# A change to a kernel

A Trainium2 kernel in raw Bass. Each change is traced through the code before it is run; then its result is given, and at the end why.

## The inputs

From the reference program:

~~~python
D_MODEL = 1024
BATCH = 1
SEQ = 512
DEPTH = 2
DEC_BATCH = 8
DEC_SEQ = 1
PAST_LEN = 512
PAGE_SIZE = 128
N_MIXERS = 2
N_HEADS = 16
HEAD_DIM = D_MODEL // N_HEADS
D_FF = 2816
CONV_WIDTH = 31
D_PLE = 256
Q_BLOCK = 128
RMS_EPS = 1e-6
LN_EPS = 1e-5
LOGIT_BIAS_INIT = -7.0
N_ATTN_LAYERS = (DEPTH + 1) // 2
N_CONV_LAYERS = DEPTH // 2
kernel_name = "stickbreaking_conformer_macaron_step"
~~~

The reference program's inputs, by name, type and shape:

~~~text
x_prompt: float32 [1, 512, 1024]
x_sample: float32 [8, 1, 1024]
cache_k: float32 [1, 40, 128, 16, 64]
cache_v: float32 [1, 40, 128, 16, 64]
state_conv: float32 [1, 8, 30, 1024]
page_table: int32 [8, 4]
p_prompt: float32 [2, 1, 512, 256]
p_sample: float32 [2, 8, 1, 256]
norm_ffn1: float32 [2, 1024]
ffn1_wg: float32 [2, 1024, 2816]
ffn1_wu: float32 [2, 1024, 2816]
ffn1_wd: float32 [2, 2816, 1024]
norm_mix: float32 [2, 1024]
attn_w_qkv: float32 [1, 1024, 3072]
attn_q_norm: float32 [1, 64]
attn_k_norm: float32 [1, 64]
attn_logit_bias: float32 [1, 16]
attn_w_o: float32 [1, 1024, 1024]
conv_w_in: float32 [1, 1024, 2048]
conv_w_dw: float32 [1, 31, 1024]
conv_b_dw: float32 [1, 1024]
conv_ln_g: float32 [1, 1024]
conv_ln_b: float32 [1, 1024]
conv_w_out: float32 [1, 1024, 1024]
norm_ffn2: float32 [2, 1024]
ffn2_wg: float32 [2, 1024, 2816]
ffn2_wu: float32 [2, 1024, 2816]
ffn2_wd: float32 [2, 2816, 1024]
norm_ple: float32 [2, 1024]
ple_w_gate: float32 [2, 1024, 1024]
ple_w_proj: float32 [2, 256, 1024]
~~~

## The kernel

This version passes the check below. Parts that the changes do not touch are left out, as marked.

~~~python
from collections import namedtuple
from contextlib import ExitStack
import concourse.bass as bass
from concourse import mybir
F32 = mybir.dt.float32
F32R = mybir.dt.float32r
BF16 = mybir.dt.bfloat16
I32 = mybir.dt.int32
ACT = mybir.ActivationFunctionType
ALU = mybir.AluOpType
AX = mybir.AxisListType
ds = bass.ds
P = 128
D = 1024
KD = D // P
# ... lines 16 to 21 left out
T = TP + NS
HALF = T // 2
# ... lines 24 to 39 left out
BLK = KD // 2 * P
# ... lines 41 to 52 left out
def build(nc, io):
    ctx = ExitStack()
    with ctx:
        def sb(name, shape, dt=F32):
            return ctx.enter_context(nc.sbuf_tensor(name, shape, dt))
        def sem(name):
            return ctx.enter_context(nc.semaphore(name))
        x = sb("x", [P, KD, T])
        w_raw = sb("w_raw", [P, 2, SLAB])
        w_hi = sb("w_hi", [P, 2, KD * P], F32R)
        w_lo = sb("w_lo", [P, 2, KD * P], F32R)
# ... lines 64 to 86 left out
        def phase_memory(start, *specs):
            with ExitStack() as stack:
                if start:
                    stack.enter_context(nc.sbuf_tensor(f"before_{specs[0][0]}", [P, start // 4], F32))
                return [stack.enter_context(nc.sbuf_tensor(n, s, d)) for n, s, d in specs]
# ... lines 92 to 96 left out
        s_act2, wx_hi, s_sum = phase_memory(
            R1, ("s_act2", [P, 2, T], F32), ("wx_hi", [P, 3, BLK], F32R), ("s_sum", [P, 4, BLK], F32))
        wx_lo, wd_hi, wd_lo = phase_memory(
            2 * T * 4 + 7 * BLK * 4, ("wx_lo", [P, 3, BLK], F32R), ("wd_hi", [P, KD * P], F32R), ("wd_lo", [P, KD * P], F32R))
        a_hi, a_lo = phase_memory(RA, ("a_hi", [P, FP, T], F32R), ("a_lo", [P, FP, T], F32R))
        h7_hi, h7_lo, w_raw1, tap4, ident4, diag_made = phase_memory(
            RH, ("h7_hi", [P, 4, 7, HALF], F32R), ("h7_lo", [P, 4, 7, HALF], F32R), ("w_raw1", [P, 8 * HALF], F32),
# ... lines 104 to 112 left out
        y, mean_4, diag4, st_rows, st = phase_memory(
            RH, ("y", [P, KD, T], F32), ("mean_4", [P, T], F32), ("diag4", [P, KD, 4, GROUPS, Q], F32),
            ("st_rows", [4 * PAD, 2, D], F32), ("st", [P, KD, NS, PAD], F32))
# ... lines 116 to 120 left out
        ps = ctx.enter_context(nc.psum_tensor("ps", [P, 4, 2, 512], F32))
# ... lines 122 to 137 left out
        def halves(ap):
            return ap.rearrange("p (b n) -> p b n", b=2)
        def slot(s):
            return ps[:, s, :, 0:HALF]
# ... lines 142 to 146 left out
        slab_used = sem("slab_used")
        evac = sem("evac")
        raw_in = [[sem(f"raw_in{c}{n}") for n in range(2)] for c in range(2)]
        s_sum_ok = sem("s_sum_ok")
        part_hi = sem("part_hi")
        part_lo = sem("part_lo")
        part_mm = sem("part_mm")
        kept_ok = sem("kept_ok")
        block_ok = sem("block_ok")
# ... lines 156 to 162 left out
        h_sum_ok = sem("h_sum_ok")
        h7_hi_ok = sem("h7_hi_ok")
        h7_lo_ok = sem("h7_lo_ok")
# ... lines 166 to 201 left out
        for layer in range(2):
            for name in (("load",) if layer == 0 else ()) + ("up1", "down1", "mix", "mixout", "up2", "down2", "ple"):
# ... lines 204 to 207 left out
                if name[:2] == "up":
# ... lines 209 to 238 left out
        def split_hi(act, n, half, j, cols=KD * P):
            act.wait_ge(slab_in[j], 16 * half + 16)
            if not isinstance(n, int) or n:
                act.wait_ge(slab_used, n - 1)
            act.activation(w_hi[:, j, 0:cols], w_raw[:, j, 0:cols], ACT.Copy).then_inc(slab_hi, 1)
        def split_lo(dve, n, j, cols=KD * P):
            dve.wait_ge(slab_hi, n + 1)
            dve.tensor_tensor(w_lo[:, j, 0:cols], w_raw[:, j, 0:cols], w_hi[:, j, 0:cols].bitcast(F32),
                              ALU.subtract).then_inc(slab_lo, 1)
        def products(pe, out, j, w0, kts, hi, lo, k0, first, last, wait_k=None, token_halves=(0, 1)):
            for k in kts:
# ... lines 250 to 252 left out
                for n, (a, b) in enumerate(((w_hi, hi), (w_hi, lo), (w_lo, hi))):
                    for b_ in token_halves:
                        ins = pe.matmul(out[:, b_, :], a[:, j, w], b[:, k0 + k, b_ * HALF:(b_ + 1) * HALF],
                                        start=(first and k == kts[0] and n == 0),
                                        stop=(last and k == kts[-1] and n == 2))
            return ins
        def x_post_act(act, at_, layer, which, m, m2):
            xm = x[:, ds(m, 1), :].rearrange("p a t -> p (a t)")
            if at_["xt"] or m > 1:
                act.wait_ge(acc_ok, at_["xt"] + m - 1)
            act.wait_ge(evac, at_["tile"] + m + 1)
            act.activation(h_hi[:, ds(m, 1), :].rearrange("p a t -> p (a t)"), xm, ACT.Copy,
                           scale=gain_col(layer, which, m)).then_inc(h_hi_ok, 1)
            act.activation(square[:, m2, :], xm, ACT.Square).then_inc(sq_ok, 1)
        def x_post_dve(dve, at_, layer, which, m):
            dve.wait_ge(h_hi_ok, at_["ht"] + m + 1)
            dve.scalar_tensor_tensor(h_lo[:, ds(m, 1), :].rearrange("p a t -> p (a t)"),
                                     x[:, ds(m, 1), :].rearrange("p a t -> p (a t)"), gain_col(layer, which, m),
                                     h_hi[:, ds(m, 1), :].rearrange("p a t -> p (a t)").bitcast(F32),
                                     ALU.mult, ALU.subtract).then_inc(h_lo_ok, 1)
        def x_add_pool(pool, at_, m, m2, first=False):
            pool.wait_ge(sq_ok, at_["xt"] + m + 1)
            if first:
# ... lines 276 to 278 left out
            else:
                pool.wait_ge(acc_ok, at_["xt"] + m)
                pool.tensor_tensor(sumsq[:, :], sumsq[:, :], square[:, m2, :], ALU.add).then_inc(acc_ok, 1)
        def stat_pe(pe, a, s=3):
            pe.wait_ge(acc_ok, a["xt"])
            for b in range(2):
                ins = pe.matmul(ps[:, s, b, 0:HALF], ones[:, :], sumsq[:, b * HALF:(b + 1) * HALF],
                                start=True, stop=True)
            ins.then_inc(stat_mm, 1)
        def stat_act(act, a, s=3):
            act.preload_act_table_set(LOG_EXP)
            act.wait_ge(stat_mm, a["norm"] + 1)
            act.activation(halves(log_ms[:, :]), slot(s), ACT.Ln, scale=1.0 / D, bias=eps[:, 0:1]).then_inc(log_ok, 1)
            act.wait_ge(log_ok, a["norm"] + 1)
            act.activation(rms[:, :], log_ms[:, :], ACT.Exp, scale=-0.5).then_inc(rms_ok, 1)
        def scaled(dve, out, s, n):
            dve.wait_ge(slab_used, n + 1)
            dve.tensor_tensor(halves(out), slot(s), halves(rms[:, :]), ALU.mult).then_inc(evac, 1)
        def add_to_x(dve, s, n, m, factor):
            dve.wait_ge(slab_used, n + 1)
            xm = x[:, ds(m, 1), :].rearrange("p a (b n) -> p (a b) n", b=2)
            dve.scalar_tensor_tensor(xm, slot(s), factor, xm, ALU.mult, ALU.add).then_inc(evac, 1)
# ... lines 301 to 304 left out
        PLAN = []
        n_down = 0
        for part, pairs in enumerate(PARTS):
            for t in range(2 * pairs):
                q = FIRST[part] + t // 2
                PLAN.append(Step(("gate", "up")[t % 2], 2 * q + t % 2, q, part, 0, KD))
# ... lines 311 to 317 left out
        UPS = [s for s, st in enumerate(PLAN) if st.kind != "down"]
        DOWNS = [s for s, st in enumerate(PLAN) if st.kind == "down"]
        KEPT_DOWNS = len(DOWNS) - KD // 2
# ... lines 321 to 337 stand in the diff
            return len(DOWNS) * fi + d
        def x_part_at(fi, d):
            return 2 * (KEPT_DOWNS * fi + d)
        def ffn_of(fi):
            layer, second = divmod(fi, 2)
            return layer, at[f"up{second + 1}", layer], at[f"down{second + 1}", layer]
        def before_of(fi):
            return at[("load", "mixout", "ple", "mixout")[fi], fi // 2 if fi != 2 else 0]
        def raw(c, n):
            return w_raw1[:, n * KD * P:(n + 1) * KD * P] if c else w_raw[:, n, 0:KD * P]
# ... lines 348 to 363 stand in the diff
        def down_slot(w, wd, st):
# ... lines 365 to 370 stand in the diff
            c = (s_gate2 if st.kind == "gate" else s_up2)
            return c[:, n // 2, n % 2 * HALF:(n % 2 + 1) * HALF]
        def hidden_at(st):
            ql = FP // 2 * (st.part % 2) + 2 * (st.q - FIRST[st.part])
# ... lines 375 to 383 stand in the diff
            act.wait_ge(part_mm, down_mm(fi, len(DOWNS) - 2 + n, 2))
        def up_load(sp, fi, u):
            layer, second = divmod(fi, 2)
            st, c = PLAN[UPS[u]], u % 2
            n_in, n_mix = at[f"up{second + 1}", layer]["slab"], at["mixout", layer]["slab"]
            for n in range(2):
                if u == 0 and fi:
                    sp.wait_ge(slab_lo, n_in - 1 + n)
                elif u == 1 and fi == 2:
                    sp.wait_ge(h7_lo_ok, 12 * fi + 12)
# ... lines 394 to 400 stand in the diff
        def raw_at(fi, u):
            return 16 * ((len(UPS) * fi + u) // 2 + 1)
        def down_load(sp, fi, d):
            layer, second = divmod(fi, 2)
# ... lines 405 to 411 stand in the diff
            else:
                sp.wait_ge(acc_ok, before_of(fi)["xt"] + KD)
            w = io[f"ffn{second + 1}_wd"][layer].rearrange("(k p) f -> p k f", p=P)
# ... lines 415 to 417 left out
        def ffn_sp(sp, fi):
# ... lines 419 to 426 left out
            for u in range(1, len(UPS)):
                if u + 2 < len(UPS):
                    up_load(sp, fi, u + 2)
                if UPS[u] + 1 < STEPS and PLAN[UPS[u] + 1].part < LAST and PLAN[UPS[u] + 1].kind == "down" and d < KEPT_DOWNS:
                    down_load(sp, fi, d)
                    d += 1
            for d in range(KEPT_DOWNS, len(DOWNS)):
# ... lines 434 to 442 stand in the diff
                    if u:
# ... lines 444 to 451 stand in the diff
            b = before_of(fi)
            for m in range(KD):
                x_add_pool(pool, b, m, m % 2, m == 0)
# ... lines 455 to 461 left out
        def mixed_act(act, fi, m):
# ... lines 463 to 465 left out
            xm = x[:, m, :]
            if m and n == 0:
                act.wait_ge(h7_lo_ok, 12 * fi + 3 * i)
            if fi == 2:
# ... lines 470 to 490 stand in the diff
            def lo(r, a, b):
                dve.wait_ge(h7_hi_ok, 12 * fi + 3 * i + r)
                dve.tensor_tensor(h7_lo[:, i, a:b, :], st[:, a + (a > 0):b + (a > 0), :], h7_hi[:, i, a:b, :].bitcast(F32),
# ... lines 494 to 522 stand in the diff
            st = PLAN[DOWNS[d]]
            if st.part == LAST:
                act.wait_ge(last_in[st.i], 16 * fi + 16)
# ... lines 526 to 532 stand in the diff
                act.wait_ge(part_mm, down_mm(fi, d - 1, 2))
            act.activation(down_slot(w_hi, wd_hi, st), down_raw(st), ACT.Copy).then_inc(down_hi, 1)
        def down_lo_dve(dve, fi, d):
            st = PLAN[DOWNS[d]]
            dve.wait_ge(down_hi, down_at(fi, d) + 1)
            dve.tensor_tensor(down_slot(w_lo, wd_lo, st), down_raw(st), down_slot(w_hi, wd_hi, st).bitcast(F32),
                              ALU.subtract).then_inc(down_lo, 1)
        def ffn_act(act, fi):
            layer, second = divmod(fi, 2)
# ... lines 542 to 548 stand in the diff
                    act.wait_ge(prod_ok, up["hid"] + st.q)
                act.activation(s_act2[:, :, :], s_gate2, ACT.Silu).then_inc(act_fn, 1)
            def ahead(u, *parts):
                for r in parts:
                    if u < len(UPS):
                        up_hi(act, fi, u, r)
# ... lines 555 to 566 stand in the diff
                    behind = PLAN[s + 1] if PLAN[s + 1].kind == "down" else None
                    if s == 0:
                        act.wait_ge(h7_lo_ok, 12 * fi + 12)
# ... lines 570 to 589 stand in the diff
                    if st.kind == "up":
                        act.wait_ge(prod_ok, up["hid"] + st.q + 1)
                        act.activation(a_hi[:, hidden_at(st), :], s_up2, ACT.Copy).then_inc(a_hi_ok, 1)
                elif st.part == LAST:
# ... lines 594 to 602 left out
        def ffn_add(dve, fi, st, n):
            dve.wait_ge(part_mm, down_mm(fi, st.n, n + 1))
            xm = halves(x[:, 2 * st.i + n, :])
            dve.scalar_tensor_tensor(xm, down_bank(st, n), 0.5, xm, ALU.mult, ALU.add).then_inc(
                evac if st.part == LAST else x_part, 1)
        def ffn_dve(dve, fi):
            layer, second = divmod(fi, 2)
            _, up, down = ffn_of(fi)
            b = before_of(fi)
            def ahead(u, *parts):
                for r in parts:
                    if u < len(UPS):
                        up_lo(dve, fi, u, r)
# ... lines 616 to 629 stand in the diff
                    dve.wait_ge(act_fn, up["fn"] + st.q + 1)
                    dve.tensor_tensor(s_up2, s_act2[:, :, :], s_up2, ALU.mult).then_inc(prod_ok, 1)
            def hidden_lo(st):
                dve.wait_ge(a_hi_ok, up["hid"] + st.q + 1)
                dve.tensor_tensor(a_lo[:, hidden_at(st), :], s_up2, a_hi[:, hidden_at(st), :].bitcast(F32),
                                  ALU.subtract).then_inc(a_lo_ok, 1)
            def x_added(m):
                if fi in (1, 3):
                    add_to_x(dve, m % 2, b["slab"] + m, m, 1.0)
            if fi == 2:
# ... lines 640 to 655 stand in the diff
                    ffn_add(dve, fi, PLAN[s - 1], 1)
                if st.kind != "down":
                    behind = PLAN[s + 1] if PLAN[s + 1].kind == "down" else None
                    sums(u + 1, 0, 2)
# ... lines 660 to 679 stand in the diff
                        ffn_add(dve, fi, behind, 0)
                    if final:
                        down_lo_dve(dve, fi, KEPT_DOWNS + 1)
                    if st.kind == "up":
                        hidden_lo(st)
                elif st.part == LAST:
# ... lines 686 to 690 left out
                        ffn_add(dve, fi, st, 1)
                    if st.i < 2:
# ... lines 693 to 718 stand in the diff
                    c = (2 * k + n) * P
                    for j, (a, h) in enumerate(((w[0], a_hi), (w[0], a_lo), (w[1], a_hi))):
                        for b in range(2):
                            ins = pe.matmul(down_bank(st, n)[:, b, :], a[:, c:c + P],
                                            h[:, hidden_k(st, k), b * HALF:(b + 1) * HALF], start=k == 0 and j == 0,
                                            stop=k == st.kt - 1 and j == 2)
                return ins
            def down(st):
                d = st.n
                if d == 0:
                    pe.wait_ge(evac, up["tile"])
                    pe.wait_ge(rms_ok, up["norm"] + 1)
                elif st.part < LAST:
# ... lines 732 to 737 stand in the diff
                    pe.wait_ge(evac, down_tile + 2 * st.i - 2)
                pe.wait_ge(down_lo, down_at(fi, d) + 1)
                last_q = FIRST[st.part] + PARTS[st.part] - 1
                if st.part == LAST and st.i == 0:
                    pe.wait_ge(a_lo_ok, up["hid"] + last_q)
                    for n in range(2):
                        down_part(st, n, range(st.kt - 2))
                    pe.wait_ge(a_lo_ok, up["hid"] + last_q + 1)
                    for n in range(2):
                        down_part(st, n, range(st.kt - 2, st.kt)).then_inc(part_mm, 1)
                else:
                    if st.i == 0:
                        pe.wait_ge(a_lo_ok, up["hid"] + last_q + 1)
                    for n in range(2):
                        down_part(st, n, range(st.kt)).then_inc(part_mm, 1)
            down_tile = ffn_of(fi)[2]["tile"]
            for s, st in enumerate(PLAN):
                if st.kind == "down":
                    down(st)
                    continue
                if s == 0:
                    if fi == 0:
# ... lines 760 to 784 stand in the diff
        def mixout_act(act):
            n0 = at["mixout", 0]["slab"]
# ... lines 787 to 796 left out
        def load_sp(sp):
            sp.dma_start(x_tok[:, :, :], io["x_prompt"][0].rearrange("(n p) f -> p n f", p=P)).then_inc(first_in[0], 16)
            sp.dma_start(xs_tok[:, :], io["x_sample"].rearrange("b a f -> (b a) f")).then_inc(first_in[0], 16)
            for which, name in enumerate(NORMS):
                r = which * 2 * KD
                sp.dma_start(vec_rows[r:r + 2 * KD, :], io[name].rearrange("l (k p) -> (l k) p", p=P)).then_inc(first_in[1], 16)
            for c, name in enumerate(("conv_b_dw", "conv_ln_g", "conv_ln_b")):
# ... lines 804 to 809 left out
            for half in range(2):
                for c, name in enumerate(("attn_q_norm", "attn_k_norm")):
# ... lines 812 to 821 left out
        def load_pool(pool):
# ... lines 823 to 836 left out
            for n, r in enumerate((0, HD)):
# ... lines 838 to 842 left out
            pool.tensor_tensor(head_at[:, :], ident[:, 0:NH], ident[:, Q:Q + NH], ALU.add).then_inc(const_ok, 1)
            for n in (2, 3):
                pool.wait_ge(const_ok, 6 + n)
                pool.tensor_tensor(head_at[:, :], head_at[:, :], ident[:, n * Q:n * Q + NH], ALU.add).then_inc(const_ok, 1)
# ... lines 847 to 850 left out
        def load_pe(pe):
            pe.wait_ge(const_ok, 1)
            pe.wait_ge(first_in[0], 32)
            def turned(m):
                if m >= 2:
                    pe.wait_ge(evac, m - 1)
# ... lines 857 to 872 left out
        def load_dve(dve):
            def x_in(m):
                dve.wait_ge(load_t, m + 1)
                dve.tensor_copy(x[:, m, 0:TP], ps[:, m % 2, 0, :])
                dve.tensor_copy(x[:, m, TP:T], ps[:, m % 2, 1, 0:NS]).then_inc(evac, 1)
# ... lines 878 to 949 left out
        def bank(hp, use):
            r = (USES * hp + use) % 4
            return ps[:, 2 + r // 2, r % 2, :]
        cs_ps = ps[:, 0, 1, HALF:HALF + PG * NH]
# ... lines 954 to 957 left out
        def os_at(b):
            return bank(min(b + 2, NP - 1), OS)[:, 0:KD]
# ... lines 960 to 965 left out
        def attn_sp(sp):
# ... lines 967 to 984 left out
            sp.wait_ge(part_mm, part_at(0, STEPS))
# ... lines 986 to 1026 left out
        def attn_pe(pe):
# ... lines 1028 to 1030 left out
            def whole(n, j, wait_k=None):
                pe.wait_ge(slab_lo, n + 1)
                pe.wait_ge(evac, t0 - n0 + n - 1)
                part(n, j, j, range(KD), wait_k).then_inc(slab_used, 1)
# ... lines 1035 to 1041 left out
            pe.wait_ge(evac, t0)
# ... lines 1043 to 1076 left out
            def v_turned(hp):
                pe.wait_ge(evac, t0 + NP + 2 * hp + 2)
                transposed(v_f, 1, vt_mm)
            def bank_free(hp, use):
                r = USES * hp + use - 4
                if r < 0:
                    return
                hp_, use_ = divmod(r, USES)
                if use_ == OS and hp_ < 2:
                    return bank_free(hp, use - 4)
                if use_ < TURNED:
                    pe.wait_ge(sg_ok, UNITS * hp_ + min(use_, UNITS - 1) + 1)
                elif use_ < OS:
                    pe.wait_ge(at_ok, UNITS * hp_ + use_ - TURNED + 1)
                elif use_ == OS:
                    pe.wait_ge(os_lo_ok, hp_ - 1)
                else:
                    pe.wait_ge(o_lo_ok, hp_ + 1)
# ... lines 1095 to 1178 left out
            def chunk(hp, c):
                s = c // 4
                n = n0 + NP + 2 * hp + 2 + s
                if c % 4 == 0:
                    pe.wait_ge(slab_lo, n + 1)
                    pe.wait_ge(evac, t0 + NP + 2 * hp + 1 + s)
# ... lines 1185 to 1192 left out
                if hp + 1 < NP:
                    ins = part(n, s, s, range(c % 4 * 2, c % 4 * 2 + 2))
                    if c % 4 == 3:
                        ins.then_inc(slab_used, 1)
# ... lines 1197 to 1267 left out
        def attn_out_pe(pe):
# ... lines 1269 to 1273 left out
            for m in range(2):
                products(pe, slot(m), m, 0, range(KD), o_hi, o_lo, 0, True, True, None, (1,)).then_inc(slab_used, 1)
            with pe.Fori(1, KD // 2) as half:
                for j in range(2):
                    m = 2 * half + j
                    pe.wait_ge(slab_lo, n0 + m + 1)
                    pe.wait_ge(evac, t0 + m - 1)
                    products(pe, slot(j), j, 0, range(KD), o_hi, o_lo, 0, True, True).then_inc(slab_used, 1)
        def attn_act(act, prev):
            n0, t0 = M["slab"], M["tile"]
            def squares(m, src, c, t):
                act.wait_ge(evac, t + 1)
                act.activation(square[:, c, :], src[:, :], ACT.Square).then_inc(sq_qk, 1)
            def factor(m, s, dst):
# ... lines 1288 to 1290 left out
                act.activation(halves(log_ms[:, :]), slot(s), ACT.Ln, scale=1.0 / HD, bias=eps[:, 0:1]).then_inc(head_log, 1)
# ... lines 1292 to 1319 left out
            def q_copied():
                for c in range(2):
                    act.wait_ge(qt_mm, c + 1)
                    act.activation(q_row[c], ps[0:NS, 3, c, :], ACT.Copy).then_inc(qt_ok, 1)
            def k_tokens(hp):
# ... lines 1325 to 1327 left out
                act.activation(k_tok[:, :, :].rearrange("p n f -> p (n f)"), flat(0), ACT.Copy).then_inc(kt_ok, 1)
                act.activation(kvs_tok[:, 0, :], ps[0:NS, 0, 1, 0:P], ACT.Copy).then_inc(kt_ok, 1)
# ... lines 1330 to 1334 left out
            def v_tokens(hp):
# ... lines 1336 to 1340 left out
                act.activation(v_tok[hp % 2].rearrange("p n f -> p (n f)"), flat(1), ACT.Copy).then_inc(vt_ok, 1)
                act.activation(kvs_tok[:, 1, :], ps[0:NS, 1, 1, 0:P], ACT.Copy).then_inc(vt_ok, 1)
# ... lines 1343 to 1363 left out
            def turned(hp, u):
# ... lines 1365 to 1373 left out
                act.activation(dst, src, ACT.Copy).then_inc(at_ok, 1)
# ... lines 1375 to 1389 left out
            def sample_hi(b):
                act.wait_ge(os_mm, b + 1)
                act.activation(sample_at(o_hi, b), os_at(b), ACT.Copy).then_inc(os_hi_ok, 1)
# ... lines 1393 to 1400 left out
            def pair_out(hp):
                act.wait_ge(o_mm, hp + 1)
                act.activation(o_hi[:, ds(hp, 1), 0:TP].rearrange("p a t -> p (a t)"), bank(hp, OUT),
                               ACT.Copy).then_inc(o_hi_ok, 1)
# ... lines 1405 to 1450 left out
        def attn_dve(dve, prev_evac, prev_lo):
# ... lines 1452 to 1456 left out
            def q_normed(m, j):
                dve.wait_ge(evac, t0 + m + 1)
# ... lines 1459 to 1486 left out
            def ready(hp):
                dve.wait_ge(evac, t0 + NP + 2 * hp + 1)
# ... lines 1489 to 1505 left out
            def page_scores(b, g):
# ... lines 1507 to 1516 left out
                dve.tensor_reduce(zs[:, b % 2, g, :], kc[:, g, :].rearrange("p (h d) -> p h d", d=HD),
                                  AX.X, ALU.add).then_inc(zs_ok, 1)
            def page_bias(b):
                z = zs[:, b % 2, :, :]
                dve.wait_ge(zs_ok, 5 * b + 4)
                dve.tensor_tensor(z, z, bias[:, :].unsqueeze(1).broadcast_to([P, PG, NH]), ALU.add).then_inc(zs_ok, 1)
            def page_sums(b):
# ... lines 1524 to 1526 left out
                dve.scalar_tensor_tensor(sps[:, :, :], zs[:, b % 2, :, :], 0.0, ls[:, :, :],
                                         ALU.max, ALU.add).then_inc(zw_ok, 1)
                dve.wait_ge(zw_ok, 4 * b + 1)
                dve.tensor_tensor(runs[:, 1, :], sps[:, 2, :], sps[:, 3, :], ALU.add).then_inc(zw_ok, 1)
                dve.tensor_copy(runs[:, 2, :], sps[:, 3, :])
                dve.wait_ge(zw_ok, 4 * b + 2)
                dve.tensor_tensor(runs[:, 0, :], runs[:, 1, :], sps[:, 1, :], ALU.add).then_inc(zw_ok, 1)
            def page_weights(b):
                z = zs[:, b % 2, :, :].rearrange("p g c -> p (g c)")
                dve.wait_ge(cs_mm, b + 1)
                dve.tensor_tensor(z, z, cs_ps, ALU.subtract).then_inc(zw_ok, 1)
# ... lines 1538 to 1547 left out
            def sample_lo(b):
                dve.wait_ge(os_hi_ok, b + 1)
                dve.tensor_tensor(sample_at(o_lo, b), os_at(b), sample_at(o_hi, b).bitcast(F32),
                                  ALU.subtract).then_inc(os_lo_ok, 1)
# ... lines 1552 to 1754 left out
        def conv_out_pe(pe):
            n0, t0 = CO["slab"], CO["tile"]
            pe.wait_ge(tail_ok, 1)
            def add(s, kk, m):
# ... lines 1759 to 1791 left out
        def conv_out_dve(dve):
            n0 = CO["slab"]
            def add(m):
# ... lines 1795 to 1799 left out
                xm = halves(x[:, m, :])
# ... lines 1801 to 1817 left out
        def conv_act(act, prev):
# ... lines 1819 to 1830 left out
            def squared(k):
                act.wait_ge(dev_ok, k + 1)
                if k >= 2:
                    act.wait_ge(d_sum_ok, k - 1)
                act.activation(square[:, k % 2, :], dev[:, :], ACT.Square).then_inc(ysq_ok, 1)
# ... lines 1836 to 2178 left out
        block = ctx.enter_context(nc.Block())
# ... lines 2180 to 2214 left out
        after = {}
# ... lines 2216 to 2281 left out
~~~

## The check

Each version is built for the chip and then run in the instruction-level simulator with its race detector on. The run must end, and the outputs must be finite and agree with the reference within bounds. A version can fail by a data race, a semaphore race, a deadlock, NaN or inf, wrong values, a read of memory that it has not written, or a refusal by the build. The simulator fills memory that was never written with NaN and refuses most reads of bytes that still belong to an earlier tile.

## Change 1, to the kernel above

~~~diff
--- before.py
+++ after.py
@@ -321,17 +321,21 @@
         def part_at(fi, s):
             return sum(2 if st.kind == "down" else 7 for st in PLAN) * fi + sum(2 if st.kind == "down" else 7 for st in PLAN[:s])
         def up_mm(fi, u, p):
-            return part_at(fi, UPS[u]) + p
+            return part_at(fi, UPS[u]) + (p + 1 if u else DONE_0[p])
+        def slot_free(fi, u, r):
+            return part_at(fi, UPS[u]) + SLOT_FREE[u > 0][r]
         def down_mm(fi, d, n):
             return part_at(fi, DOWNS[d]) + n
         def split_at(fi, u):
             return 6 * (len(UPS) * fi + u)
+        def split_done(fi, u, r):
+            return split_at(fi, u) + 1 + (r if u else ORDER_0.index(r))
         def sum_at(fi, u):
             return 4 * (len(UPS) * fi + u)
         def kept_at(fi, u):
-            return 3 * (len(UPS) * fi + u)
+            return 4 * (len(UPS) * fi + u)
         def block_at(fi, u):
-            return 5 * (len(UPS) * fi + u)
+            return (3 * len(UPS) + 2) * fi + 3 * u + (2 if u else 0)
         def scale_at(fi, u):
             return len(UPS) * fi + u
         def down_at(fi, d):
@@ -348,16 +352,16 @@
         def quarter(c, n, odd):
             return raw(c, n).rearrange("p (k o c) -> p k o c", o=2, c=P)[:, :, odd, :]
         def slot_of(hi, wx, r):
-            if r in (1, 2, 3):
-                return wx[:, r - 1, :]
-            return (hi[:, 0, :], hi[:, 1, 0:BLK], hi[:, 1, BLK:])[(0, 4, 5).index(r)]
+            if r in (2, 4, 5):
+                return wx[:, (2, 4, 5).index(r), :]
+            return (hi[:, 0, :], hi[:, 1, 0:BLK], hi[:, 1, BLK:])[(0, 1, 3).index(r)]
         def split_source(u, r):
-            if r in (1, 2, 3, 5):
-                return s_sum[:, (1, 2, 3, 5).index(r), :]
-            return quarter(u % 2, 1, 1) if r == 4 else raw(u % 2, 0)
+            if 0 < r < 5:
+                return s_sum[:, SUM[r - 1], :]
+            return quarter(u % 2, 1, 1) if r == 5 else raw(u % 2, 0)
         def split_target(hi, wx, r):
             out = slot_of(hi, wx, r)
-            return out.rearrange("p (k c) -> p k c", c=P) if r == 4 else out
+            return out.rearrange("p (k c) -> p k c", c=P) if r == 5 else out
         def down_raw(st):
             cols = 2 * st.kt * P
             return raw(*divmod(st.i, 2))[:, 0:cols] if st.part == LAST else square[:, :, :].rearrange("p b t -> p (b t)")[:, 0:cols]
@@ -365,6 +369,8 @@
             return (w[:, st.i % 2, :] if st.part == LAST else wd[:, :])[:, 0:2 * st.kt * P]
         def bank_of(n):
             return ps[:, 2 + n // 2, n % 2, 0:HALF]
+        def first_bank(p):
+            return {5: ps[:, 0, 0, 0:HALF], 6: bank_of(3)}[p] if p > 4 else bank_of(BANK[p])
         def down_bank(st, n):
             return slot((2 if st.part == LAST and st.i % 2 == 0 else 0) + n)
         def block_of(st, n):
@@ -375,9 +381,14 @@
             return slice(ql, ql + 2)
         def hidden_k(st, k):
             return FP // 2 * (st.part % 2) + k
-        BANK = (0, 1, 2, 3, 0, 1, 2)
-        ROW = (0, 1, 3, 5, 4, 6, 2)
-        READY = (1, 1, 2, 3, 4, 5, 6)
+        SLOT = (0, 0, 1, 2, 3, 4, 5)
+        ORDER_0 = (0, 2, 4, 5, 1, 3)
+        SUM = (1, 0, 2, 3)
+        BANK = (0, 1, 0, 2, 0, 2, 0)
+        ROW = (0, 2, 4, 1, 5, 3, 6)
+        ROW_IN = (1, 1, 2, 2, 3, 3, 3)
+        DONE_0 = (1, 3, 5, 2, 7, 4, 6)
+        SLOT_FREE = ((3, 5, 2, 7, 4, 6), (2, 3, 4, 5, 6, 7))
         def raw_free(sp, fi, n):
             sp.wait_ge(down_lo, down_at(fi, len(DOWNS) - 4 + n) + 1)
         def hi_free(act, fi, n):
@@ -394,7 +405,7 @@
                 elif u == 1 and fi:
                     sp.wait_ge(slab_used, n_mix + 1)
                 elif u > 1:
-                    sp.wait_ge(part_lo, split_at(fi, u - 2) + 5)
+                    sp.wait_ge(part_lo, split_at(fi, u - 2) + 6)
                     sp.wait_ge(s_sum_ok, sum_at(fi, u - 2) + 4)
                 w = io[f"ffn{second + 1}_w{st.kind[0]}"][layer]
                 sp.dma_start(raw(c, n).rearrange("p (k c) -> p k c", k=KD), slab_src(w, 2 * st.q + n)).then_inc(raw_in[c][n], 16)
@@ -405,7 +416,7 @@
             st = PLAN[DOWNS[d]]
             if st.part == LAST:
                 u = len(UPS) - 2 + st.i // 2
-                sp.wait_ge(part_lo, split_at(fi, u) + 5)
+                sp.wait_ge(part_lo, split_at(fi, u) + 6)
                 sp.wait_ge(s_sum_ok, sum_at(fi, u) + 4)
             elif d:
                 sp.wait_ge(down_lo, down_at(fi, d))
@@ -434,9 +445,9 @@
                 down_load(sp, fi, d)
         def sums_dve(dve, fi, u, first, last):
             a11, a12, a21, a22 = (quarter(u % 2, b, o) for b in range(2) for o in range(2))
-            s1, s3, s2, s4 = (s_sum[:, b, :].rearrange("p (k c) -> p k c", c=P) for b in range(4))
-            for b, (out, one, two, op) in list(enumerate(((s1, a21, a22, ALU.add), (s3, a11, a21, ALU.subtract),
-                                                          (s2, s1, a11, ALU.subtract), (s4, a12, s2, ALU.subtract))))[first:last]:
+            s1, s2, s3, s4 = (s_sum[:, b, :].rearrange("p (k c) -> p k c", c=P) for b in range(4))
+            for b, (out, one, two, op) in list(enumerate(((s1, a21, a22, ALU.add), (s2, s1, a11, ALU.subtract),
+                                                          (s3, a11, a21, ALU.subtract), (s4, a12, s2, ALU.subtract))))[first:last]:
                 if b == 0:
                     dve.wait_ge(raw_in[u % 2][0], raw_at(fi, u))
                     dve.wait_ge(raw_in[u % 2][1], raw_at(fi, u))
@@ -444,8 +455,8 @@
                         dve.wait_ge(part_lo, split_at(fi, u - 1) + 6)
                     elif fi:
                         dve.wait_ge(slab_used, at["up1", 1]["slab"] if fi == 2 else at["mixout", fi // 2]["slab"])
-                elif b > 1:
-                    dve.wait_ge(s_sum_ok, sum_at(fi, u) + (1, 3)[b - 2])
+                elif b % 2:
+                    dve.wait_ge(s_sum_ok, sum_at(fi, u) + b - b // 2)
                 dve.tensor_tensor(out, one, two, op).then_inc(s_sum_ok, 1)
         def ffn_pool(pool, fi):
             _, _, down = ffn_of(fi)
@@ -470,21 +481,23 @@
                 act.wait_ge(x_new, m + 1)
             else:
                 act.wait_ge(evac, b["tile"] + m + 1)
-            act.activation(st[:, 2 * n:2 * n + 2, :].rearrange("p b t -> p (b t)"), xm, ACT.Copy,
+            act.activation(st[:, 3:5, :] if n else st[:, 0:3:2, :], halves(xm), ACT.Copy,
                            scale=gain_col(layer, 2 * second, m)).then_inc(h_in_ok, 1)
             def squared():
                 if b["xt"] or m > 1:
                     act.wait_ge(acc_ok, b["xt"] + m - 1)
                 act.activation(square[:, m % 2, :], xm, ACT.Square).then_inc(sq_ok, 1)
+            def hi(a, b):
+                act.activation(h7_hi[:, i, a:b, :], st[:, a + (a > 0):b + (a > 0), :], ACT.Copy).then_inc(h7_hi_ok, 1)
             act.wait_ge(h_in_ok, KD * fi + m + 1)
             if n == 0:
-                act.activation(h7_hi[:, i, 0, :], st[:, 0, :], ACT.Copy).then_inc(h7_hi_ok, 1)
-                squared()
+                act.wait_ge(h_sum_ok, 16 * fi + 4 * i + 1)
+                hi(0, 2)
             else:
-                act.activation(h7_hi[:, i, 1:3, :], st[:, 2:4, :], ACT.Copy).then_inc(h7_hi_ok, 1)
+                hi(2, 4)
                 act.wait_ge(h_sum_ok, 16 * fi + 4 * i + 4)
-                act.activation(h7_hi[:, i, 3:7, :], st[:, 4:8, :], ACT.Copy).then_inc(h7_hi_ok, 1)
-                squared()
+                hi(4, 7)
+            squared()
         def mixed_dve(dve, fi, m):
             st = h_sum[fi]
             i, n = divmod(m, 2)
@@ -494,29 +507,29 @@
                                   ALU.subtract).then_inc(h7_lo_ok, 1)
             dve.wait_ge(h_in_ok, KD * fi + m + 1)
             if n == 0:
-                dve.tensor_tensor(st[:, 4, :], st[:, 1, :], st[:, 0, :], ALU.subtract).then_inc(h_sum_ok, 1)
-                lo(1, 0, 1)
+                dve.tensor_tensor(st[:, 1, :], st[:, 2, :], st[:, 0, :], ALU.subtract).then_inc(h_sum_ok, 1)
+                lo(1, 0, 2)
             else:
                 dve.wait_ge(h_sum_ok, 16 * fi + 4 * i + 1)
-                dve.tensor_tensor(st[:, 5, :], st[:, 3, :], st[:, 4, :], ALU.subtract).then_inc(h_sum_ok, 1)
-                dve.tensor_tensor(st[:, 6, :], st[:, 3, :], st[:, 1, :], ALU.subtract).then_inc(h_sum_ok, 1)
+                dve.tensor_tensor(st[:, 5, :], st[:, 4, :], st[:, 1, :], ALU.subtract).then_inc(h_sum_ok, 1)
+                dve.tensor_tensor(st[:, 6, :], st[:, 4, :], st[:, 2, :], ALU.subtract).then_inc(h_sum_ok, 1)
                 dve.wait_ge(h_sum_ok, 16 * fi + 4 * i + 2)
-                dve.tensor_tensor(st[:, 7, :], st[:, 2, :], st[:, 5, :], ALU.subtract).then_inc(h_sum_ok, 1)
-                lo(2, 1, 3)
-                lo(3, 3, 7)
+                dve.tensor_tensor(st[:, 7, :], st[:, 3, :], st[:, 5, :], ALU.subtract).then_inc(h_sum_ok, 1)
+                lo(2, 2, 4)
+                lo(3, 4, 7)
         def up_hi(act, fi, u, r):
-            if r in (0, 4):
-                act.wait_ge(raw_in[u % 2][r // 4], raw_at(fi, u))
+            if r in (0, 5):
+                act.wait_ge(raw_in[u % 2][r // 5], raw_at(fi, u))
             else:
-                act.wait_ge(s_sum_ok, sum_at(fi, u) + (1, 2, 3, 5).index(r) + 1)
+                act.wait_ge(s_sum_ok, sum_at(fi, u) + SUM[r - 1] + 1)
             n_in = ffn_of(fi)[1]["slab"]
             if u:
-                act.wait_ge(part_mm, up_mm(fi, u - 1, r + 2))
-            elif r in (0, 4) and n_in:
-                act.wait_ge(slab_used, n_in - 1 + r // 4)
+                act.wait_ge(part_mm, slot_free(fi, u - 1, r))
+            elif r in (0, 1, 3) and n_in:
+                act.wait_ge(slab_used, n_in - 1 + (r > 0))
             act.activation(split_target(w_hi, wx_hi, r), split_source(u, r), ACT.Copy).then_inc(part_hi, 1)
         def up_lo(dve, fi, u, r):
-            dve.wait_ge(part_hi, split_at(fi, u) + r + 1)
+            dve.wait_ge(part_hi, split_done(fi, u, r))
             dve.tensor_tensor(split_target(w_lo, wx_lo, r), split_source(u, r), split_target(w_hi, wx_hi, r).bitcast(F32),
                               ALU.subtract).then_inc(part_lo, 1)
         def down_hi_act(act, fi, d):
@@ -526,7 +539,7 @@
             else:
                 act.wait_ge(down_in, 16 * (KEPT_DOWNS * fi + d + 1))
             if st.part == LAST and st.i < 2:
-                act.wait_ge(part_mm, up_mm(fi, len(UPS) - 1, 7 if st.i else 2))
+                act.wait_ge(part_mm, slot_free(fi, len(UPS) - 1, 5 if st.i else 0))
             elif st.part == LAST:
                 act.wait_ge(part_mm, down_mm(fi, d - 2, 2))
             elif d:
@@ -542,7 +555,7 @@
             _, up, down = ffn_of(fi)
             def kept(st, p, n):
                 act.wait_ge(part_mm, up_mm(fi, st.n, p))
-                act.activation(block_of(st, n), bank_of(BANK[p - 1]), ACT.Copy).then_inc(kept_ok, 1)
+                act.activation(block_of(st, n), bank_of(BANK[p]), ACT.Copy).then_inc(kept_ok, 1)
             def silu(st):
                 act.wait_ge(scaled_ok, scale_at(fi, st.n))
                 if st.q:
@@ -555,12 +568,12 @@
             ahead(0, 0)
             if fi == 2:
                 mixed_act(act, fi, KD - 1)
-                ahead(0, 1, 2, 3, 4, 5)
+                ahead(0, 2, 4, 5, 1, 3)
             else:
                 mixed_act(act, fi, KD - 2)
-                ahead(0, 1, 2, 3)
+                ahead(0, 2, 4, 5)
                 mixed_act(act, fi, KD - 1)
-                ahead(0, 4, 5)
+                ahead(0, 1, 3)
             for s, st in enumerate(PLAN):
                 u, final = st.n, st.kind != "down" and st.n == len(UPS) - 1
                 if st.kind != "down":
@@ -570,20 +583,30 @@
                     if st.kind == "up" and s > 1:
                         silu(st)
                         act.wait_ge(a_lo_ok, up["hid"] + st.q)
-                    kept(st, 1, 0)
+                    kept(st, 0, 0)
                     if behind:
                         down_hi_act(act, fi, behind.n)
                     if s == 1:
                         silu(st)
-                    ahead(u + 1, 0)
+                    if s:
+                        ahead(u + 1, 0)
                     if final:
                         down_hi_act(act, fi, KEPT_DOWNS)
+                    kept(st, 2, 1)
+                    if s:
+                        ahead(u + 1, 1)
+                    else:
+                        ahead(u + 1, 0)
                     kept(st, 3, 3)
-                    ahead(u + 1, 1, 2)
-                    kept(st, 5, 1)
-                    ahead(u + 1, 3, 4)
-                    if s == 0:
+                    if s:
+                        ahead(u + 1, 2, 3, 4)
+                    else:
+                        ahead(u + 1, 1, 2)
                         stat_act(act, up, 1)
+                        kept(st, 4, 2)
+                        ahead(u + 1, 3, 4)
+                    if s:
+                        kept(st, 6, 2)
                     ahead(u + 1, 5)
                     if final:
                         down_hi_act(act, fi, KEPT_DOWNS + 1)
@@ -616,14 +639,15 @@
             def sums(u, first, last):
                 if u < len(UPS):
                     sums_dve(dve, fi, u, first, last)
-            def block(st, p, n, bank, other):
+            def block(st, p, n, bank):
                 dve.wait_ge(part_mm, up_mm(fi, st.n, p))
-                dve.tensor_tensor(block_of(st, n), bank_of(bank), block_of(st, other), ALU.add).then_inc(block_ok, 1)
+                dve.tensor_tensor(block_of(st, n), bank, block_of(st, n), ALU.add).then_inc(block_ok, 1)
             def whole_block(st):
                 c = s_gate2 if st.kind == "gate" else s_up2
                 if st.n == 0:
                     dve.wait_ge(rms_ok, up["norm"] + 1)
-                dve.wait_ge(block_ok, block_at(fi, st.n) + 5)
+                dve.wait_ge(kept_ok, kept_at(fi, st.n) + 4)
+                dve.wait_ge(block_ok, block_at(fi, st.n + 1))
                 dve.tensor_tensor(c, c, rms[:, :].unsqueeze(1).broadcast_to([P, 2, T]), ALU.mult).then_inc(scaled_ok, 1)
                 if st.kind == "up":
                     dve.wait_ge(scaled_ok, scale_at(fi, st.n) + 1)
@@ -640,16 +664,16 @@
                 ahead(0, 0)
                 mixed_dve(dve, fi, KD - 1)
                 sums(0, 0, 4)
-                ahead(0, 1, 2, 3, 4, 5)
+                ahead(0, 2, 4, 5, 1, 3)
             else:
                 x_added(KD - 2)
                 ahead(0, 0)
                 mixed_dve(dve, fi, KD - 2)
                 sums(0, 0, 4)
-                ahead(0, 1, 2, 3)
+                ahead(0, 2, 4, 5)
                 x_added(KD - 1)
                 mixed_dve(dve, fi, KD - 1)
-                ahead(0, 4, 5)
+                ahead(0, 1, 3)
             for s, st in enumerate(PLAN):
                 u, final = st.n, st.kind != "down" and st.n == len(UPS) - 1
                 if s and PLAN[s - 1].kind == "down" and PLAN[s - 1].part < LAST:
@@ -660,20 +684,26 @@
                     if behind:
                         down_lo_dve(dve, fi, behind.n)
                     dve.wait_ge(kept_ok, kept_at(fi, u) + 1)
-                    block(st, 2, 0, 1, 0)
+                    block(st, 1, 0, bank_of(1))
                     ahead(u + 1, 0)
                     if final:
                         down_lo_dve(dve, fi, KEPT_DOWNS)
                     sums(u + 1, 2, 4)
                     ahead(u + 1, 1, 2)
                     dve.wait_ge(kept_ok, kept_at(fi, u) + 3)
-                    block(st, 5, 2, 3, 1)
-                    dve.wait_ge(block_ok, block_at(fi, u) + 2)
-                    dve.tensor_tensor(block_of(st, 3), block_of(st, 2), block_of(st, 3), ALU.add).then_inc(block_ok, 1)
-                    ahead(u + 1, 3)
-                    block(st, 6, 2, 1, 2)
-                    ahead(u + 1, 4)
-                    block(st, 7, 1, 2, 1)
+                    if s:
+                        block(st, 4, 3, bank_of(0))
+                        ahead(u + 1, 3)
+                        block(st, 5, 1, bank_of(2))
+                        ahead(u + 1, 4)
+                    else:
+                        block(st, 3, 1, bank_of(2))
+                        dve.wait_ge(block_ok, block_at(fi, u) + 2)
+                        block(st, 5, 1, first_bank(5))
+                        block(st, 4, 3, bank_of(0))
+                        dve.wait_ge(kept_ok, kept_at(fi, u) + 4)
+                        block(st, 6, 2, first_bank(6))
+                        ahead(u + 1, 3, 4)
                     whole_block(st)
                     ahead(u + 1, 5)
                     if behind:
@@ -693,26 +723,29 @@
                         down_lo_dve(dve, fi, st.n + 2)
         def ffn_pe(pe, fi):
             _, up, down = ffn_of(fi)
-            def product(s, p, ks, start=True, stop=True):
-                out = bank_of(BANK[p])
-                r = (0, 0, 1, 2, 3, 4, 5)[p]
-                w = [slot_of(hi, wx, r) for hi, wx in ((w_hi, wx_hi), (w_lo, wx_lo))]
+            def product(s, p, ks):
+                out = bank_of(BANK[p]) if s else first_bank(p)
+                opens = p in ((0, 1, 3) if s else (0, 1, 3, 5, 6))
+                closes = p in ((1, 5, 6) if s else (1, 3, 4, 5, 6))
+                w = [slot_of(hi, wx, SLOT[p]) for hi, wx in ((w_hi, wx_hi), (w_lo, wx_lo))]
                 at_k = [(2 * k + p if p < 2 else k) * P for k in range(KD // 2)]
                 for k in ks:
                     if s == 0:
-                        pe.wait_ge(h7_lo_ok, 12 * fi + 3 * k + (1, 2, 2, 3, 3, 3, 3)[ROW[p]])
+                        pe.wait_ge(h7_lo_ok, 12 * fi + 3 * k + ROW_IN[ROW[p]])
                     for n, (a, h) in enumerate(((w[0], h7_hi), (w[0], h7_lo), (w[1], h7_hi))):
                         ins = pe.matmul(out, a[:, at_k[k]:at_k[k] + P], h[:, k, ROW[p], :],
-                                        start=start and p < 4 and k == 0 and n == 0 or start and p == 5 and k == 0 and n == 0,
-                                        stop=k == KD // 2 - 1 and n == 2 and p not in (0, 2), skip_group_check=p in (0, 2, 4, 6))
+                                        start=opens and k == 0 and n == 0, stop=closes and k == KD // 2 - 1 and n == 2,
+                                        skip_group_check=not (opens and closes))
                 return ins
             def weights_ready(u, p):
-                pe.wait_ge(part_lo, split_at(fi, u) + READY[p])
+                pe.wait_ge(part_lo, split_done(fi, u, SLOT[p]))
             def bank_free(u, p):
                 if p == 0:
-                    pe.wait_ge(kept_ok, kept_at(fi, u - 1) + 3)
-                elif p < 4:
-                    pe.wait_ge(block_ok, block_at(fi, u - 1) + (4, 5, 2)[p - 1])
+                    pe.wait_ge(kept_ok, kept_at(fi, u - 1) + 4)
+                    if u == 1:
+                        pe.wait_ge(block_ok, block_at(fi, 0) + 4)
+                elif p in (1, 3):
+                    pe.wait_ge(block_ok, block_at(fi, u - 1) + (1, 3 if u > 1 else 2)[p // 2])
             def down_part(st, n, ks):
                 w = [down_slot(hi, wd, st) for hi, wd in ((w_hi, wd_hi), (w_lo, wd_lo))]
                 for k in ks:
@@ -732,6 +765,7 @@
                     pe.wait_ge(x_part, x_part_at(fi, d))
                 elif st.i == 0:
                     pe.wait_ge(block_ok, block_at(fi, len(UPS)))
+                    pe.wait_ge(kept_ok, kept_at(fi, len(UPS)))
                 elif st.i == 1:
                     pe.wait_ge(x_part, x_part_at(fi, KEPT_DOWNS))
                 else:
@@ -760,25 +794,31 @@
                         pe.wait_ge(vec_ok, 4)
                     elif fi == 3:
                         pe.wait_ge(evac, at["mixout", 1]["tile"] + 4)
-                    for p in range(4):
-                        weights_ready(st.n, p)
-                        product(s, p, range(KD // 2 - 1))
-                    for p in range(4):
-                        product(s, p, range(KD // 2 - 1, KD // 2)).then_inc(part_mm, 1)
-                for p in range(4 if s == 0 else 0, 7):
+                    pe.wait_ge(evac, up["tile"] - 1)
+                    early, late = range(KD // 2 - 1), range(KD // 2 - 1, KD // 2)
+                    for p in (0, 1, 3, 5, 6):
+                        weights_ready(0, p)
+                        product(s, p, early)
+                    for p in (0, 3, 1, 5):
+                        product(s, p, late).then_inc(part_mm, 1)
+                    weights_ready(0, 2)
+                    pe.wait_ge(kept_ok, kept_at(fi, 0) + 1)
+                    product(s, 2, range(KD // 2)).then_inc(part_mm, 1)
+                    product(s, 6, late).then_inc(part_mm, 1)
+                    weights_ready(0, 4)
+                    pe.wait_ge(evac, up["tile"])
+                    stat_pe(pe, up, 1)
+                    pe.wait_ge(kept_ok, kept_at(fi, 0) + 2)
+                    product(s, 4, range(KD // 2)).then_inc(part_mm, 1)
+                    continue
+                for p in range(7):
                     weights_ready(st.n, p)
-                    if s:
-                        bank_free(st.n, p)
-                    if p == 4:
-                        pe.wait_ge(kept_ok, kept_at(fi, st.n) + 1)
-                    if p == 5:
-                        pe.wait_ge(block_ok, block_at(fi, st.n) + 1)
+                    bank_free(st.n, p)
+                    if p in (2, 4, 5):
+                        pe.wait_ge(kept_ok, kept_at(fi, st.n) + (1, 2, 3)[(2, 4, 5).index(p)])
                     if p == 6:
-                        pe.wait_ge(kept_ok, kept_at(fi, st.n) + 2)
+                        pe.wait_ge(block_ok, block_at(fi, st.n) + 2)
                     product(s, p, range(KD // 2)).then_inc(part_mm, 1)
-                    if s == 0 and p == 5:
-                        pe.wait_ge(evac, up["tile"])
-                        stat_pe(pe, up, 1)
         def mixout_sp(sp):
             for m in range(2, KD):
                 load_slab(sp, at["mixout", 0]["slab"] + m, m % 2, slab_src(io["attn_w_o"][0], m), KD)
~~~

### Trace

1. Hunks in order.
- Count helpers: `up_mm` via `DONE_0`, new `slot_free`, `split_done`, `kept_at` 4 per step, `block_at` 3 per step plus 2.
- `slot_of`, `split_source`, `split_target`: slots 0, 1, 3 in `w_hi`/`w_lo`; 2, 4, 5 in `wx`.
- `first_bank`, tables `SLOT`, `ORDER_0`, `SUM`, `BANK`, `ROW`, `ROW_IN`, `DONE_0`, `SLOT_FREE`.
- `up_load`, `down_load`: `part_lo` +5 becomes +6.
- `sums_dve`: s2 and s3 swap places.
- `mixed_act`, `mixed_dve`: rows of `h_sum` and `h7` reordered.
- `up_hi`, `up_lo`, `down_hi_act`: new waits.
- `ffn_act`, `ffn_dve`: new `kept` and `block` sequences.
- `product`, `bank_free`, `down`, `ffn_pe`: new accumulation groups, banks and order.

2. Algebra. With A blocks as weights, s1=a21+a22, s2=s1-a11, s3=a11-a21, s4=a12-s2. The rows become st0=B11, st2=B12, st1=B12-B11, st3=B21, st4=B22, st5=B22-st1, st6=B22-B12, st7=B21-st5. `hi(0,2)` copies st0:2, `hi(2,4)` copies st3:5, `hi(4,7)` copies st5:8. `ROW` then gives p0=a11·B11, p1=a12·B21, p2=s2·st5, p3=s1·st1, p4=s3·st6, p5=s4·B22, p6=a22·st7. The Winograd results are p0+p1, p0+p2+p3+p5, p0+p2+p4+p6 and p0+p2+p4+p3.

For s>0, bank 0 runs through p0, p2, p4, p6 and bank 2 through p3, p5. `kept` stores p0, p0+p2, p3 and the full bank 0; `block` adds bank 1 to block 0, p0+p2+p4 to block 3, p3+p5 to block 1. All four match. For s==0, block 1 receives p3 and p5 separately, block 2 is p0+p2+p4 plus p6. These match too.

3. Are the increments counted right? First step order on TensorE: p0, p3, p1, p5, p2, p6, p4, giving 1 to 7, which is `DONE_0 = (1, 3, 5, 2, 7, 4, 6)`. Slots free at 3, 5, 2, 7, 4, 6, as `SLOT_FREE[0]`. `kept`: four in either branch. `block`: five at s==0, three later; `block_at(fi, 1)` is base+5 and `block_at(fi, 2)` base+8. Split completion for u=0 follows `ORDER_0`: r=1 is fifth, r=3 sixth. Both queues call `ahead(0, ...)` in that order. Counts close.

4. Is a partial sum overwritten before it is read? For s>0, p2 waits kept+1, p4 kept+2, p5 kept+3 and p6 block+2, the last being `block(st, 4, 3, bank_of(0))`. Next step's p0 waits kept+4; at u=1 also block+4, the first step's read of bank 0 for block 3. p1 waits block+1. p3 waits block+3, or block+2 after the first step, the read of p3. The first step's p5 and p6 banks differ from bank 0 to 2. Slot 0 there waits `evac` at `up["tile"] - 1`, so the m=6 tile is out; slot 1 for the statistics still waits the full `evac`. Closed.

5. Accumulation flags. At s==0, p0 opens bank 0, and p2, p4 continue it; p1, p3, p5, p6 own their banks. Later p0, p1, p3 open, p1, p5, p6 close. The PSUM page of the Trainium skill says a start clears bits over the whole bank, but each open group here has its own bank, and the hardware allows a synchronised read in the middle of a group.

6. Does the first step deadlock? ScalarE: kept p0 (needs 1), kept p2 (needs 5), split 0 (needs 3), kept p3, splits 1, 2 (need 5, 2), statistics, kept p4. TensorE needs kept+1 for p2; the statistics matmul precedes its kept+2 wait, and p4 follows. VectorE needs split 0, then 1 and 2, then kept+3, all reached before the statistics. `rms_ok` comes from ScalarE. Nothing waits backwards.

A later step: ScalarE split 0 waits p1, kept p2 then lets p4 go, kept p3 lets p5 go, split 4 waits p5, kept p6 waits p6. VectorE reaches block 4 after splits 1, 2 and kept+3, which releases p6. No cycle. In `mixed_act`, `h_sum_ok` +1 depends only on `h_in_ok`, already incremented.

7. Sources and slots. `up_hi` for r=1 waits `SUM[0]+1`=2, the count after s2. s4 waits 2 and so sees s2. r=5 reads raw half 1, therefore the loads now wait +6. The final down split writes `w_hi[1]` (slots 1 and 3) after 7. Slot 3 is released by 5, so this is ample. `wx` first writes for u=0 follow s1 and s4, whose chain carries the `slab_used` wait; r=1 and 3 wait `slab_used` for `w_hi[1]`.

8. `h_sum` reuse: the next pair's write waits `h7_lo_ok` at 3i, after every lo of the pair, and lo waits hi. `st[:, 0:3:2, :]` and `halves(xm)` are both [P, 2, HALF]. Row 2 is written one m earlier than before; what aliased it is in left-out lines.

9. Can two engines read one bank together? At s==0, `kept(st, 4, 2)` on ScalarE and `block(st, 4, 3, bank_of(0))` on VectorE both wait only for `part_mm` 7 as regards that bank, so both can read bank 0 at once. The Trainium skill's PSUM page says such reads collide on silicon, reads against reads included. Both only read, and their destinations, block 2 and block 3, differ, so no byte race exists. Whether the simulator's detector counts read-read in one bank is not settled by printed lines. Elsewhere p3's two readers are ordered by kept+3, and p4's later readers by p6.

10. Weighing. Algebra, counts, slot release and queue order close. The one open exposure is the unsynchronised pair of reads in step 9; a detector of bank conflicts would report it as a data race. In bytes, nothing conflicts and the values are right. The riskiest new write is the in-place accumulation into bank 0, closed by kept+1 for p2, kept+2 for p4 and, in later steps, block+2 for p6. A pass is the likelier forecast, with a bank conflict as the rival.

Verdict before the run: it passes the check (chance of passing: 66 in 100).

### Result

The version failed with a data race.

~~~text
PsumBankConflict: PSUM bank conflict (core 0): DVE READ(ps) and the earlier Activation READ(ps) both use PSUM bank 4, partitions 0-31, and nothing orders them: the earlier instruction is Activation instruction #43 and engine DVE is only synchronized with Activation instructions through #40.
Prior Instruction I-2470 : ACT Activation wait:S[part_mm]>=7 out=[dt.float32@s_all_set+520:[[2080, 128], [1, 260]]] in=[dt.float32@ps_set+2048:[[4096, 128], [1, 260]], 0, 1, 0] func=ActivationFunctionType.Copy  update:S[kept_ok]++1
Current Instruction I-6845 : DVE TensorTensor wait:S[part_mm]>=7 out=[dt.float32@s_all_set+780:[[2080, 128], [1, 260]]] in=[dt.float32@ps_set+2048:[[4096, 128], [1, 260]], dt.float32@s_all_set+780:[[2080, 128], [1, 260]]] op=AluOpType.add  update:S[block_ok]++1
~~~

## Trying a fix

Step 9 found it. Bank 4 is `bank_of(0)`: Activation #43 is `kept(st, 4, 2)`, the DVE read `block(st, 4, 3, bank_of(0))`, both behind `part_mm` 7. DVE knows Activation only through #40, slot 2's split. It must wait for the fourth `kept_ok` first.

~~~diff
--- before.py
+++ after.py
@@ -701,6 +701,6 @@
                         dve.wait_ge(block_ok, block_at(fi, u) + 2)
                         block(st, 5, 1, first_bank(5))
+                        dve.wait_ge(kept_ok, kept_at(fi, u) + 4)
                         block(st, 4, 3, bank_of(0))
-                        dve.wait_ge(kept_ok, kept_at(fi, u) + 4)
                         block(st, 6, 2, first_bank(6))
                         ahead(u + 1, 3, 4)
~~~

The fourth `kept_ok` comes from the copy itself, so the two reads of the bank are ordered. ScalarE reaches that copy with splits and sums that VectorE has already supplied, so no cycle appears, and `block_ok` keeps its order and counts. In later steps `kept(st, 6, 2)` already follows block 3's read through TensorE. The remaining risk is a second fault hidden by the first, such as what shares `h_sum` or slot 0 in left-out lines. Chance of passing: 82 in 100.

The patched version passed the check.

With the moved wait in place the check reported no second fault; the patched version was not run on a chip. The patch cures the fault. It gives up a little freedom: block 3's addition must now follow the copy in the first step. The `u == 1` wait in `bank_free` is still needed, since VectorE still reads bank 0 there.

## Why change 1 failed

The rule stands in the Trainium skill's PSUM page: two engines may not use one bank and quadrant at once, reads against reads included. A shared wait on the producing matmul orders neither reader against the other.

Before the change VectorE never read bank 0 for these products. It read bank 2 after ScalarE's copy, behind a product that had waited for `kept_at(fi, st.n) + 2`.

On a chip. The page measured ScalarE-read with VectorE-read raising `PSUM_COLLISION`, with mostly wrong data for overlapping readers. Whether these two overlap in time on a chip is not run.

The trace in hindsight. Step 9 found the exact pair, the bank and the skill's rule, then excused it: "Both only read, and their destinations, block 2 and block 3, differ, so no byte race exists." Step 10 weighed the pair by bytes, although it says itself that a detector of bank conflicts would report it. Placing `kept_at(fi, u) + 4` after the block already gave the failure.

Step 10's "In bytes, nothing conflicts and the values are right" does not clear the pair, since colliding reads on a chip mostly return wrong data. Step 4 closed the later write into bank 0 correctly, but it weighed only TensorE writes against readers.

The removed code had no such pair: there block 3 was formed from `block_of(st, 2)` in SBUF.

To carry over. When a change gives a PSUM bank a second reader on another engine in the same quadrant, look for a wait, or a chain of waits through other engines, that orders the two reads; a shared wait on the producing matmul does not, and reads against reads count as a conflict.
